# A change to a kernel

A Trainium2 kernel in raw Bass. Each change is traced through the code before it is run; then its result is given, and at the end why.

## The inputs

From the reference program:

~~~python
D_MODEL = 1024
BATCH = 1
SEQ = 512
DEPTH = 1
MIX_WIDTH = D_MODEL
ATTN_WIDTH = D_MODEL // 2
GDN_WIDTH = MIX_WIDTH - ATTN_WIDTH
DIFF_HEAD_DIM = 128
DIFF_QK_DIM = DIFF_HEAD_DIM // 2
DIFF_HEADS = ATTN_WIDTH // DIFF_HEAD_DIM
ATTN_BLOCK = 128
GDN_HEAD_DIM = 128
GDN_HEADS = GDN_WIDTH // GDN_HEAD_DIM
CONV_WIDTH = 4
GDN_CHUNK = 64
IN_COLS = 3 * ATTN_WIDTH + 4 * GDN_WIDTH + 2 * GDN_HEADS
N_KEYS = 128
N_EXPERTS = N_KEYS * N_KEYS
PEER_HEADS = 8
PEER_TOPK = 16
PEER_KEY_DIM = 256
PEER_HALF = PEER_KEY_DIM // 2
PEER_BLOCK = 128
MOD_CHUNKS = 6
NORM_EPS = 1e-6
NEG_INF = -1e30
kernel_name = "hymba_diffattn_gdn_peer_layer"
_drawn_inputs = setup_inputs
def setup_inputs(seed: int = 0) -> dict:
    key = jax.random.key(seed)
    ks = jax.random.split(key, 24)
    D = D_MODEL
    def nrm(k, shape, scale):
        return jax.random.normal(k, shape, jnp.float32) * scale
    dt = jnp.exp(jax.random.uniform(ks[10], (DEPTH, GDN_HEADS), jnp.float32,
                                    minval=math.log(1e-3), maxval=math.log(1e-1)))
    return {
        "x": nrm(ks[0], (BATCH, SEQ, D), 1.0),
        "c": nrm(ks[1], (BATCH, D), 1.0),
        "w_mod": nrm(ks[2], (DEPTH, D, MOD_CHUNKS * D), 0.5 * D ** -0.5),
        "b_mod": nrm(ks[3], (DEPTH, MOD_CHUNKS * D), 0.01),
        "pre_mix_gain": 1.0 + nrm(ks[4], (DEPTH, D), 0.02),
        "post_mix_gain": 1.0 + nrm(ks[5], (DEPTH, D), 0.02),
        "pre_ffn_gain": 1.0 + nrm(ks[6], (DEPTH, D), 0.02),
        "post_ffn_gain": 1.0 + nrm(ks[7], (DEPTH, D), 0.02),
        "w_in": nrm(ks[8], (DEPTH, D, IN_COLS), D ** -0.5),
        "conv_w": nrm(ks[9], (DEPTH, CONV_WIDTH, 3 * GDN_WIDTH), CONV_WIDTH ** -0.5),
        "a_log": jnp.log(jax.random.uniform(ks[11], (DEPTH, GDN_HEADS), jnp.float32,
                                             minval=1.0, maxval=16.0)),
        "dt_bias": dt + jnp.log(-jnp.expm1(-dt)),
        "lambda_q1": nrm(ks[12], (DEPTH, DIFF_QK_DIM), 0.1),
        "lambda_k1": nrm(ks[13], (DEPTH, DIFF_QK_DIM), 0.1),
        "lambda_q2": nrm(ks[14], (DEPTH, DIFF_QK_DIM), 0.1),
        "lambda_k2": nrm(ks[15], (DEPTH, DIFF_QK_DIM), 0.1),
        "attn_norm_gain": 1.0 + nrm(ks[16], (DEPTH, DIFF_HEAD_DIM), 0.02),
        "gdn_norm_gain": 1.0 + nrm(ks[17], (DEPTH, GDN_HEAD_DIM), 0.02),
        "w_out": nrm(ks[18], (DEPTH, MIX_WIDTH, D), MIX_WIDTH ** -0.5),
        "w_query": nrm(ks[19], (DEPTH, D, PEER_HEADS * PEER_KEY_DIM), D ** -0.5),
        "sub_keys": nrm(ks[20], (DEPTH, PEER_HEADS, 2, N_KEYS, PEER_HALF), PEER_HALF ** -0.5),
        "expert_down": nrm(ks[21], (DEPTH, N_EXPERTS, D), D ** -0.5),
        "expert_up": nrm(ks[22], (DEPTH, N_EXPERTS, D), D ** -0.5),
    }
def setup_inputs(seed=0):
    import zlib
    import numpy as np
    out = dict(_drawn_inputs(seed))
    spreads = {}
    factors = {'post_ffn_gain': 8.0, 'lambda_q2': 4.591, 'gdn_norm_gain': 3.018}
    for name, (base, spread) in spreads.items():
        noise = np.random.default_rng([zlib.crc32(name.encode()), seed]).standard_normal(out[name].shape)
        drawn = base * np.exp(spread * noise) if base else spread * noise
        out[name] = __import__('jax').numpy.asarray(drawn.astype(out[name].dtype))
    for name, factor in factors.items():
        out[name] = (out[name] * factor).astype(out[name].dtype)
    return out
~~~

## The kernel

This version passes the check below. Parts that the changes do not touch are left out, as marked.

~~~python
import math
from contextlib import ExitStack
import concourse.bass as bass
from concourse import mybir
F32 = mybir.dt.float32
F32R = mybir.dt.float32r
BF16 = mybir.dt.bfloat16
I32 = mybir.dt.int32
U32 = mybir.dt.uint32
ALU = mybir.AluOpType
ACT = mybir.ActivationFunctionType
AX_X = mybir.AxisListType.X
P = 128
D = 1024
SEQ = 512
KD = D // P
NB = SEQ // P
# ... lines 18 to 30 left out
T_VA, T_Z, T_KQ, T_GDN, T_OUT, T_QUERY = 0, 4, 8, 16, 28, 36
# ... lines 32 to 57 left out
    half, r = divmod(m, 24)
    return (3 * half + r % 2, r // 2) if r < 16 else (3 * half + 2, r - 16)
def build(nc, x, c, mod_tiles, mod_bias_col, gain_cols, in_tiles,
# ... lines 61 to 66 left out
    with ExitStack() as ctx:
        def sem(name):
            return ctx.enter_context(nc.semaphore(name))
# ... lines 70 to 87 left out
        gate_m = at("gate_m", [P, D], F32)
# ... lines 89 to 96 left out
        xn = at("xn", [P, NB, D], F32)
# ... lines 98 to 104 left out
        xs2 = at("xs2", [P, NB, D], F32, cursor[0] - 4 * D * 4)
# ... lines 106 to 152 left out
        def out_weights(n):
            if n >= T_QUERY - 2:
                return ((whi_x, wlo_x), (whi_y, wlo_y))[n - (T_QUERY - 2)]
# ... lines 156 to 173 left out
        rstd = small[:, 8:12]
        ssq2 = small[:, 32:40]
        asm = small[:, 40:52].rearrange("p (s v) -> p s v", s=2)
        rx = small[:, 56:60]
# ... lines 178 to 192 left out
        bank = [ctx.enter_context(nc.psum_tensor(f"bank{i}", [P, 512], F32)) for i in range(8)]
        cursor[0] = phase
        S = at("S", [P, NB, 2 * PH, P], F32)
# ... lines 196 to 246 left out
        s_used = sem("split_used")
# ... lines 248 to 259 left out
        s_msq = sem("mean_square")
        s_rt = sem("root")
# ... lines 262 to 286 left out
        s_l2n = sem("qk_normed")
        s_lam = sem("lambda_sums_then_gdn_rows")
        s_lame = sem("lambda_exp_then_gdn_rows_exp")
        s_sc = sem("attn_scores")
        s_mx = sem("attn_max")
        s_ex = sem("attn_exp")
        s_pd = sem("attn_diff")
        s_pt = sem("attn_transposed")
        s_ptc = sem("attn_transposed_copied")
        s_av = sem("attn_values")
        s_oa = sem("attn_out_copied")
        s_gB = sem("gdn_decay_spread")
        s_gc = sem("gdn_cumsum")
        s_gcc = sem("gdn_cumsum_copied")
        s_row = sem("gdn_decay_rows")
        s_du = [sem("gdn_decay_args"), sem("gdn_decay_args_transposed")]
        s_de = sem("gdn_decay_exp")
        s_kg = sem("gdn_grams")
        s_tc = sem("inv_T_transpose_copied")
        s_tm = sem("inv_T_updated")
        s_tr = sem("inv_T_transposed")
        s_L = sem("gdn_L")
        s_LT = sem("gdn_L_transposed")
        s_LTc = sem("gdn_LT_copied")
        s_t0 = sem("inv_first_T")
        s_vt = sem("gdn_vk_transposed")
        s_vtd = sem("gdn_qk_and_vk_scaled")
        s_lm = sem("inv_masked")
        s_pp = sem("inv_P")
        s_pc = sem("inv_P_copied")
        s_tt = sem("inv_update")
        s_td = sem("inv_T_ready")
        s_uw = sem("gdn_uw")
        s_uwc = sem("gdn_uw_copied")
        s_t1 = sem("inv_first_T_transposed")
        s_qg = sem("q_decayed")
        s_car = sem("scan_state_decayed")
        s_osq = sem("gdn_head_squares")
        s_asq = sem("attn_head_squares_then_roots")
        s_ams = sem("attn_mean_squares_then_inverse_roots")
        s_ona = sem("attn_heads_normed")
        s_wS = sem("scan_wS")
        s_vn = sem("scan_vnew")
        s_kv = sem("scan_kv")
        s_qkv = sem("scan_outputs")
        s_st = sem("scan_state")
        s_oc = sem("scan_out_copied")
        s_oms = sem("head_mean_squares")
        s_omr = sem("head_roots")
        s_on = sem("heads_normed")
        s_oT = sem("o_transposed")
        s_ohi = sem("o_hi")
        s_olo = sem("o_lo")
        s_xr = sem("x_again_landed")
        s_rx = sem("x1_inverse_root")
        s_yg = sem("y_gated")
        s_x1 = [sem(f"x1_ready{b}") for b in range(NB)]
        s_x1o = sem("x1_stored")
        s_key = sem("keys_landed")
        s_qT = sem("query_copied")
        s_qs = sem("key_scores")
        s_S = sem("key_scores_copied")
        s_act = sem("gelu_done")
        s_ast = [sem(f"act_stored{i}") for i in range(2)]
        s_best = sem("topk_best")
        s_gexp = sem("topk_exp")
        s_zm = sem("zeros_made")
        s_zst = sem("gate_cells_zeroed")
        s_mrg = sem("merged_gates_ready")
        s_sct = [sem(f"gate_groups_scattered{i}") for i in range(2)]
        s_ain, AIN0 = s_modl[0:4], 16 * 7
        s_gin, GIN0 = s_modl[4:8], 16 * 5
        s_cf = sem("coef_ready")
        s_chi = sem("coef_hi")
        s_clo = sem("coef_lo")
        s_x1l = sem("x1_landed")
        s_idx = sem("sparse_picks_ready")
        s_asp = [sem(f"picked_acts_landed{i}") for i in range(2)]
        s_csp = sem("picked_coefs_ready")
        s_rowl = [sem(f"picked_row_pair_landed{i}") for i in range(ROWS // 2)]
# ... lines 367 to 372 stand in the diff
        s_out = sem("out_stored")
        def mod_slot(m):
            if m < 16:
                return modr[:, m % 8, :], s_modl[m % 8], 16 * (m // 8 + 1)
            if m < 24:
                return modx[:, m % 4, :], s_modl[m % 4], 16 * (m // 4 - 1)
            count = (m - 24) // 8 + (5 if m % 8 < 4 else 3)
            return (modz[m % 8][:] if m < 40 else modf[:, m % 8, :]), s_modl[m % 8], 16 * count
        def raw_wait(eng, n):
            eng.wait_ge(s_raw[n % RAW], 16 * (n // RAW + 1))
        block = ctx.enter_context(nc.Block())
        @block.sync
        def _(sp):
            dq = sp.dma_start
            dq(c_row[:], c.partition_broadcast(P)).then_inc(s_crow, 16)
            for b in range(NB):
                dq(xn[:, b, :], x[b]).then_inc(s_x, 16)
            for dst, src in [(gaincol[:], gain_cols), (modbcol[:], mod_bias_col), (baw[:], ba_w)]:
                dq(dst, src).then_inc(s_c, 16)
            def load_mod(m):
                if m == 16:
                    sp.wait_ge(s_xT, KD)
                if 8 <= m < 16:
                    sp.wait_ge(s_modu, m - 7)
                if 20 <= m < 24:
                    sp.wait_ge(s_modu, m - 3)
                if m == 24:
                    sp.wait_ge(s_av, H * NB)
                if 26 <= m < 40:
                    sp.wait_ge(s_uw, NB)
                if 32 <= m < 40:
                    sp.wait_ge(s_modu, m - 7)
                dst, landed, _ = mod_slot(m)
                dq(dst, mod_tiles[m]).then_inc(landed, 16)
            def load_raw(n, src):
                if n >= RAW:
                    sp.wait_ge(s_lo, n - RAW + 1)
                dq(raw[:, n % RAW, :], src).then_inc(s_raw[n % RAW], 16)
            for m in range(16):
                load_mod(m)
                if m % 4 == 3:
                    for n in (m // 2 - 1, m // 2):
                        load_raw(n, in_tiles[4 * (n % 2) + n // 2])
            for dst, src in [(mrow[:, 0:48], conv_col),
                             (hgain, head_gain_cols),
                             (alog4, a_log.partition_broadcast(P)),
                             (dt4, dt_bias.partition_broadcast(P)),
                             (lam_in, lambdas.partition_broadcast(P))]:
                dq(dst, src).then_inc(s_hc, 16)
            for n in range(T_KQ, T_OUT):
                for m in range(2 * n, min(2 * n + 2, 24)):
                    load_mod(m)
                load_raw(n, in_tiles[n])
            for n in range(4):
                load_raw(T_OUT + n, out_tiles[n])
            gate_cells = gate_flat[0:CELLS].rearrange("(p q) -> p q", p=P)
            sp.wait_ge(s_zm, 1)
            for q in range(TD * P // (NB * SEQ)):
                dq(gate_cells[:, q * NB * SEQ:(q + 1) * NB * SEQ], zeros[:]).then_inc(s_zst, 16)
            for m in range(24, 32):
                load_mod(m)
            for n in range(4, 8):
                load_raw(T_OUT + n, out_tiles[n])
                for m in range(2 * n + 24, 2 * n + 26):
                    load_mod(m)
            sp.wait_ge(s_on, NB)
            for b in range(NB):
                dq(xn[:, b, :], x[b]).then_inc(s_xr, 16)
            for n in range(4):
                load_raw(T_QUERY + n, query_tiles[n])
            for b in range(NB):
                sp.wait_ge(s_x1[b], 1)
                dq(x1_dram[b], xn[:, b, :]).then_inc(s_x1o, 16)
            sp.wait_ge(s_hlo, 2 * KD)
            sp.wait_ge(s_x1o, 16 * NB)
            dq(keys[:], keys_t).then_inc(s_key, 16)
            for n in range(4, 16):
                load_raw(T_QUERY + n, query_tiles[n])
            for n in range(AHEAD):
                load_raw(T_DOWN + n, expert_tiles[n])
# ... lines 453 to 496 left out
            for b in FINISH:
                for half in range(2):
                    if b == FINISH[-1] or half == 0:
                        sp.wait_ge(s_yo[b], half + 1)
                    if b == FINISH[-1]:
                        w = slice(half * 512, (half + 1) * 512)
# ... lines 503 to 507 left out
        def _(pool):
# ... lines 509 to 536 left out
            lows(T_KQ, T_OUT)
# ... lines 538 to 544 left out
            for n in range(T_OUT, T_OUT + 2):
# ... lines 546 to 552 left out
            for n in range(T_OUT + 2, T_QUERY):
# ... lines 554 to 557 left out
            lows(T_QUERY, T_DOWN)
# ... lines 559 to 602 left out
        def _(act):
            sc = nc.scalar
            def hi(n):
                raw_wait(act, n)
                if n >= T_DOWN:
                    sc.copy(whi4[:, n % WSLOT, :], raw[:, n % RAW, :]).then_inc(s_hi, 1)
                    return
                if n >= SPLIT:
                    act.wait_ge(s_used, n - SPLIT + 1)
                sc.copy(whi[:, n % SPLIT, :], raw[:, n % RAW, :]).then_inc(s_hi, 1)
# ... lines 613 to 615 left out
            sc.activation(rx[:, 0:1], eps_t, ACT.Sqrt)
            act.wait_ge(s_x, 16 * NB)
            for b in range(2):
                sc.activation(qkvT[:, 0:2, :], xn[:, b, :].rearrange("p (a n) -> p a n", a=2),
# ... lines 620 to 622 left out
            sc.activation(rstd, ssq, ACT.Sqrt, scale=1.0 / D, bias=eps_t).then_inc(s_rt, 1)
            act.wait_ge(s_rst, 1)
            for b in range(2):
                last = sc.mul(xn[:, b, :], xn[:, b, :], rstd[:, b:b + 1])
# ... lines 627 to 642 left out
            hi(0)
# ... lines 644 to 649 left out
            hi(1)
# ... lines 651 to 653 left out
            hi(2)
            h_made(2)
            h_made(3)
            hi(3)
            for q in range(2, 4):
                h_made(2 * q)
                h_made(2 * q + 1)
                hi(2 * q)
                hi(2 * q + 1)
# ... lines 663 to 678 left out
            hi(T_KQ)
            act.wait_ge(s_used, T_KQ - 1)
            for b in range(NB):
                sc.copy(va[:, b, :], bank[b][:]).then_inc(s_nat, 1)
            hi(T_KQ + 1)
            act.wait_ge(s_used, T_KQ)
            for b in range(NB):
                sc.activation(zs[:, b, :], bank[4 + b][:], ACT.Silu).then_inc(s_nat, 1)
            def kq_copy(n):
                act.wait_ge(s_used, n + 1)
# ... lines 689 to 691 left out
            hi(T_KQ + 2)
            kq_copy(T_KQ)
            hi(T_KQ + 3)
# ... lines 695 to 717 left out
            for s in range(T_OUT - SLOT0):
                hi(SLOT0 + s + 2)
# ... lines 720 to 764 left out
            act.wait_ge(s_conv, 12)
            def silu_v(h):
                last = sc.activation(qkvT[:, 8 + h, :], qkvT[:, 8 + h, :], ACT.Silu)
                if h == H - 1:
                    last.then_inc(s_silu, 1)
            def head_squares(b, g0, junk):
                for g in range(g0, g0 + H):
                    last = sc.activation(junk[:, b, (g % H) * HD:(g % H + 1) * HD],
                                         onat[:, b, g * HD:(g + 1) * HD], ACT.Square,
                                         accum_out=o_ms[:, 8 * b + g:8 * b + g + 1])
                return last
            for n in range(6 * NB):
                t = n % NB
                act.wait_ge(s_pp, n + 1)
                if n >= NB:
                    act.wait_ge(s_tt, n - NB + 1)
                if n < 5 * NB:
                    sc.copy(PM[:, t, :], bank[t % 2][:]).then_inc(s_pc, 1)
                else:
                    sc.copy(PM[CJ:P, t, 0:H * CJ], bank[t % 2][CJ:P, 0:H * CJ]).then_inc(s_pc, 1)
                if n in V_STEPS:
                    silu_v(V_STEPS.index(n))
                if n in ASQ_STEPS:
                    b = ASQ_STEPS.index(n)
                    act.wait_ge(s_oa, H * NB)
                    last = head_squares(b, 0, vbeta)
                    if b == NB - 1:
                        last.then_inc(s_asq, 1)
                if n == 11:
                    act.wait_ge(s_ams, 1)
                    sc.activation(heads(0), heads(0), ACT.Sqrt).then_inc(s_asq, 1)
                if 2 <= n < 5 * NB + 2:
                    m = n - 2
                    act.wait_ge(s_tr, m + 1)
                    sc.copy(TT[:, m % NB, :], bank[4 + m % 2][:]).then_inc(s_tc, 1)
            for t in range(NB):
                act.wait_ge(s_uw, t + 1)
                if t == 0:
                    act.wait_ge(s_qg, 1)
                sc.copy(u[:, t, :], bank[2 * (t % 2)][:])
                sc.copy(wT[:, t, :], bank[2 * (t % 2) + 1][:]).then_inc(s_uwc, 1)
            def gate_copy(g):
                act.wait_ge(s_gsp, g + 1)
                for half in range(2):
                    last = sc.copy((gate_m, gate_f)[g][:, half * 512:(half + 1) * 512],
                                   bank[GATE_BANK[g] + half][:])
                last.then_inc(s_gate, 1)
            def o_rounded(k):
                act.wait_ge(s_oT, k + 1)
                sc.activation(o_hi(k), bank[6 + k % 2][:], ACT.Identity,
                              scale=hgain[:, k // 4:k // 4 + 1]).then_inc(s_ohi, 1)
            o_rounded(0)
            o_rounded(1)
            gate_copy(0)
            for c in range(NCH):
                act.wait_ge(s_qkv, c + 1)
                sc.copy(onat[:, c, 512:1024], bank[2 + c % 2][:]).then_inc(s_oc, 1)
                if c < 2:
                    o_rounded(2 + c)
                act.wait_ge(s_oc, c + 1)
                head_squares(c, H, TT).then_inc(s_osq, 1)
                for n in (c - 1, c) if c == NCH - 1 else (c - 1,):
                    if n >= 0:
                        act.wait_ge(s_oms, n + 1)
                        rows = o_ms[:, 8 * n + 4:8 * n + 8]
                        sc.activation(rows, rows, ACT.Sqrt).then_inc(s_omr, 1)
            for k in range(4, KD):
                if k in (4, 6):
                    hi(T_OUT + k // 2)
                o_rounded(k)
            def y_square(b, half):
                return sc.activation(osq[:, (2 * b + half) * 512:(2 * b + half + 1) * 512],
                                     bank[4 * half + b][:], ACT.Square,
                                     accum_out=ssq2[:, 2 * b + half:2 * b + half + 1])
            for n in range(T_OUT + 4, T_QUERY):
                raw_wait(act, n)
                if n < T_OUT + 6:
                    act.wait_ge(s_used, n - SPLIT + 1)
                sc.copy(out_weights(n)[0][:], raw[:, n % RAW, :].rearrange("p (a n) -> p a n", a=2)
                        ).then_inc(s_hi, 1)
# ... lines 845 to 871 stand in the diff
                act.wait_ge(s_used, T_QUERY + n + 1)
                if n >= 2:
                    act.wait_ge(s_qs, n - 1)
                sc.copy(qTs[:, n % 2, :], bank[n % 4][:]).then_inc(s_qT, 1)
                hi(T_QUERY + n + 2)
            def hi_of_down(i, j, t0):
                n = T_DOWN + 3 + t0 + j
                act.wait_ge(s_raw[n % RAW], i * 16 + 16 * (n // RAW + 1))
                sc.copy(whi4[:, n % WSLOT, :], raw[:, n % RAW, :]).then_inc(s_hi, 1)
            def gelu_of(i, j, t0, guarded=True):
                act.wait_ge(s_used, i * 4 + (T_DOWN + t0 + j + 1))
                if guarded:
                    act.wait_ge(s_ast[j % 2], i * 32 + 16 * ((t0 + j) // 2))
                sc.activation(aout[:, j % 2, :], bank[DOWN_BANK[j]][:], ACT.Gelu).then_inc(s_act, 1)
            def down_tiles(t0, count):
                with act.Fori(0, count // 4) as i:
                    for j in range(4):
                        hi_of_down(i, j, t0)
                        gelu_of(i, j, t0)
            def picked_exp(b):
                act.wait_ge(s_best, b + 1)
                sc.activation(pick[:, 2, :], best[:].rearrange("p h k -> p (h k)"),
                              ACT.Exp).then_inc(s_gexp, 1)
            hi(T_DOWN + 2)
            for j in range(4):
                hi_of_down(0, j, 0)
                gelu_of(0, j, 0, j >= 2)
            at_tile = 4
            for b in range(NB):
                down_tiles(at_tile, BEST[b] - 1 - at_tile)
                at_tile = BEST[b] - 1
                picked_exp(b)
            down_tiles(at_tile, GATE_TILE - at_tile)
            gate_copy(1)
            down_tiles(GATE_TILE, N_TILES - 4 - GATE_TILE)
            def round_coef(t, j):
                act.wait_ge(s_cf, t + 1)
                sc.copy(chi[:, j % WSLOT, :], coef[:, j % WSLOT, :]).then_inc(s_chi, 1)
            for j in range(4):
                hi_of_down(0, j, N_TILES - 4)
                gelu_of(0, j, N_TILES - 4)
                if j >= 1:
                    round_coef(j - 1, j - 1)
            def up_ahead(t, i, j, more):
                if more:
                    act.wait_ge(s_used, t + T_UP)
                    round_coef(t + 3, j + 3)
                    n = T_UP + 3 + j
                    act.wait_ge(s_raw[n % RAW], i * 16 + 16 * (n // RAW + 1))
                    sc.copy(whi4[:, n % WSLOT, :], raw[:, n % RAW, :]).then_inc(s_hi, 1)
            with act.Fori(0, N_TILES // 4 - 1) as i:
                for j in range(4):
                    up_ahead(i * 4 + j, i, j, True)
            up_ahead(N_TILES - 4, N_TILES // 4 - 1, 0, True)
            def out_square(b, half):
                w = slice(half * 512, (half + 1) * 512)
                return sc.activation(yo[:, b, w], ysp[:, w] if b == NG else bank[2 * b + half][:],
                                     ACT.Square, accum_out=ssq2[:, 2 * b + half:2 * b + half + 1])
            for n, b in enumerate(FINISH):
                for half in range(2):
                    if b < NG:
                        act.wait_ge(s_yb, NB - 1 + 2 * b + half + 1)
                    elif half == 0:
                        act.wait_ge(s_axpy, PICKS)
                    last = out_square(b, half)
                last.then_inc(s_yq, 1)
                act.wait_ge(s_ym, NB + n + 1)
                sc.activation(rstd[:, b:b + 1], rstd[:, b:b + 1], ACT.Sqrt).then_inc(s_yr, 1)
        @block.tensor
        def _(pe):
            mm = nc.tensor.matmul
            def split_wait(n):
                pe.wait_ge(s_lo, n + 1)
            def column_tile(slot, out_bank, h_low=None, whi=whi, wlo=wlo):
                for k in range(KD):
                    if h_low is not None:
                        pe.wait_ge(s_hlo, h_low + k + 1)
                    w = slice(k * P, (k + 1) * P)
                    mm(out_bank[:], whi[:, slot, w], act_hi[:, k, :], start=(k == 0), stop=False)
                    mm(out_bank[:], whi[:, slot, w], act_lo[:, k, :], start=False, stop=False)
                    last = mm(out_bank[:], wlo[:, slot, w], act_hi[:, k, :], start=False,
                              stop=(k == KD - 1))
                last.then_inc(s_used, 1)
            def natural_tile(slot, q, banks, block_done=None, a_hi=lambda k: act_hi[:, k, :],
                             a_lo=lambda k: act_lo[:, k, :], scan_copied=False):
                for b in range(NB):
                    if scan_copied and b == 2:
                        pe.wait_ge(s_oc, NCH)
                    for kk in range(2):
                        k = 2 * q + kk
                        w = slice(kk * 512, (kk + 1) * 512)
                        a = slice(b * P, (b + 1) * P)
# ... lines 964 to 969 left out
                last.then_inc(s_used, 1)
# ... lines 971 to 976 left out
            for k in range(KD):
                for b in range(NB):
                    last = nc.tensor.transpose(bank[k][:, b * P:(b + 1) * P],
                                               xn[:, b, k * P:(k + 1) * P], ident[:])
# ... lines 981 to 1003 left out
            def scores(i):
# ... lines 1005 to 1013 left out
                for m in range(2):
                    r = slice(m * QK, (m + 1) * QK)
# ... lines 1016 to 1046 left out
            for s in range(T_OUT - SLOT0):
# ... lines 1048 to 1063 left out
            def blk(t):
                return slice(t * P, (t + 1) * P)
            def hs(h):
                return slice(h * HD, (h + 1) * HD)
# ... lines 1068 to 1246 left out
            def out_tile(n):
                split_wait(n)
                pe.wait_ge(s_olo, 2 * (n - T_OUT) + 2)
                natural_tile(n % SPLIT, n % 4, bank[0:4], None, o_hi, o_lo, n == T_OUT)
            for n in range(T_OUT, T_OUT + 2):
                out_tile(n)
                for k in range(2 * (n - T_OUT) + 4, 2 * (n - T_OUT) + 6):
                    head_transposes(k)
            for n in range(T_OUT + 2, T_OUT + 4):
                out_tile(n)
            for b in range(NB):
                for q in range(4):
                    n = T_OUT + 4 + q
# ... lines 1260 to 1268 left out
                    if b == NB - 1:
                        last.then_inc(s_used, 1)
                if b < NB - 1:
                    last.then_inc(s_yb, 1)
            pe.wait_ge(s_xs, NB)
            pe.wait_ge(s_xs1, 1)
            for k in range(KD):
# ... lines 1276 to 1280 left out
                for b in range(NB):
                    last = nc.tensor.transpose(bank[4 + k % 4][:, blk(b)], xs2[:, b, blk(k)], ident[:])
# ... lines 1283 to 1293 left out
            for n in range(17):
                if n < 16:
                    split_wait(T_QUERY + n)
# ... lines 1297 to 1320 left out
            def up_half(j, b, half, start, stop):
                a = blk(b)
                w = slice(half * 512, (half + 1) * 512)
# ... lines 1324 to 1330 left out
            def up_tile(t, j, start):
# ... lines 1332 to 1338 left out
                last.then_inc(s_used, 1)
# ... lines 1340 to 1346 left out
            for b in range(NG):
                for half in range(2):
# ... lines 1349 to 1353 left out
                    last.then_inc(s_yb, 1)
        @block.vector
        def _(dve):
            v = nc.vector
            tt, ts, stt = v.tensor_tensor, v.tensor_scalar, v.scalar_tensor_tensor
# ... lines 1359 to 1391 left out
            def mod_columns(half, k0, k1):
                v.drain()
                w = slice(k0, k1)
# ... lines 1395 to 1397 left out
                stt(out=acol[:, half, w], in0=acol[:, half, w], scalar=1.0, in1=gaincol[:, half, w],
# ... lines 1399 to 1413 left out
            for b in range(2, NB):
                v.tensor_tensor_reduce(out=qkvT[:, 2 * b:2 * b + 2, :].rearrange("p a n -> p (a n)"),
                                       in0=xn[:, b, :], in1=xn[:, b, :], scale=1.0, scalar=0.0, op0=ALU.mult,
                                       op1=ALU.add, accum_out=ssq[:, b:b + 1]).then_inc(s_xsd, 1)
            dve.wait_ge(s_c, 16 * 3)
            for q in range(4):
                for m in range(4 * q, 4 * q + 4):
                    mod_tile(m)
                    if m == 0:
                        dve.wait_ge(s_rt, 1)
                        v.reciprocal(rstd, rstd).then_inc(s_rst, 1)
                        v.drain()
                        for b in range(2, NB):
                            last = ts(xn[:, b, :], xn[:, b, :], rstd[:, b:b + 1], None, ALU.mult)
# ... lines 1428 to 1443 left out
            def conv(n):
                dve.wait_ge(s_used, T_GDN + n + 1)
# ... lines 1446 to 1448 left out
                for j in (2, 1, 0):
                    s = 3 - j
                    v.drain()
                    last = stt(out=o[:, s:], in0=ps[:, 0:SEQ - s], scalar=conv_w[:, n, j:j + 1],
# ... lines 1453 to 1474 left out
            stt(out=g16(G_AY), in0=g16(G_Y), scalar=-1.0, in1=g16(G_Y), op0=ALU.mult,
# ... lines 1476 to 1478 left out
            stt(out=g16(G_SP), in0=g16(G_Y), scalar=0.0, in1=g16(G_SP), op0=ALU.max, op1=ALU.add)
            v.drain()
            v.reciprocal(g16(G_BETA), g16(G_BETA))
            stt(out=th(g16(G_LOG)), in0=th(g16(G_SP)), scalar=-1.0,
                in1=alog4.unsqueeze(1).to_broadcast([P, NB, H]), op0=ALU.mult, op1=ALU.mult)
            def biased(i):
                h, b = divmod(i, NB)
                n = (b + 1) * P
                if b == 0:
                    stt(out=bias[:, h % 2, :], in0=rel[:], scalar=-(2.0 ** (-8.0 * (h + 1) / H)),
# ... lines 1489 to 1499 left out
            def difference(i):
# ... lines 1501 to 1508 left out
                stt(out=pr[:, i % 2, 0, 0:n], in0=pr[:, i % 2, 1, 0:n], scalar=a[:, 1:2],
# ... lines 1510 to 1518 left out
            for s in range(T_OUT - SLOT0):
# ... lines 1520 to 1523 left out
                if SLOT0 + s == T_OUT - 1:
                    dve.wait_ge(s_used, T_OUT)
                    decay_spread()
                    attn_out(s - 2)
                if T_GDN <= SLOT0 + s < T_OUT:
# ... lines 1529 to 1535 left out
            for t in range(NB):
                dve.wait_ge(s_row, t + 1)
                row = by_head(bank[ROW_BANK[t]][:])
                for out, m, ready in ((LM, M_NOT_STRICT, s_du[0]), (QKT, M_NOT_U, s_du[1])):
                    for h in range(H):
                        last = stt(out=out[:, t, h * HD:(h + 1) * HD], in0=row[:, h, :],
# ... lines 1542 to 1548 left out
            def qk_normed(n):
                dve.wait_ge(s_l2e, n + 1)
                c = L2_ORDER[n]
                stt(out=qkvT[:, c, :], in0=qkvT[:, c, :], scalar=HD ** -0.5 if c < 4 else 1.0,
                    in1=l2r[:, c, :], op0=ALU.mult, op1=ALU.mult).then_inc(s_l2n, 1)
            def first_level(t):
                dve.wait_ge(s_kg, t + 1)
                dve.wait_ge(s_de, t + 1)
                for h in range(H):
                    w = slice(h * HD, (h + 1) * HD)
                    last = stt(out=LM[:, t, w], in0=LM[:, t, w],
# ... lines 1560 to 1601 left out
                dve.wait_ge(s_tt, 5 * NB + t + 1)
                ts(by_head(TT[0:CJ, t, :])[:, :, CJ:HD],
                   bank[2 + t % 2][0:CJ, 0:H * CJ].rearrange("p (h n) -> p h n", h=H), -1.0, None,
                   ALU.mult).then_inc(s_td, 1)
            for n in range(5 * NB):
                updated(n)
                if n in QK_STEPS:
                    decayed_qk(QK_STEPS.index(n))
                if n in VK_STEPS:
                    if n == VK_STEPS[0]:
                        dve.wait_ge(s_asq, 1)
                        ts(heads(0), heads(0), 1.0 / HD, EPS, ALU.mult, ALU.add).then_inc(s_ams, 1)
                    scaled_vk(VK_STEPS.index(n))
                if n == VK_STEPS[3]:
                    dve.wait_ge(s_asq, 2)
                    v.reciprocal(heads(0), heads(0))
                if n + NB < 5 * NB:
                    v.drain()
                    masked(n + NB)
            for t in range(NB):
                joined(t)
            for b in range(NB):
                o = by_head(onat[:, b, 0:512])
                tt(o, o, o_ms[:, 8 * b:8 * b + 4].unsqueeze(2).to_broadcast([P, H, P]),
                   ALU.mult).then_inc(s_ona, 1)
            def mean_squares(t):
                dve.wait_ge(s_osq, t + 1)
                rows = o_ms[:, 8 * t + 4:8 * t + 8]
                ts(rows, rows, 1.0 / HD, EPS, ALU.mult, ALU.add).then_inc(s_oms, 1)
            def gated_heads(t):
                dve.wait_ge(s_osq, t + 1)
                o = onat[:, t, 512:1024]
                tt(o, o, zs[:, t, :], ALU.mult)
            def normed_heads(t):
                dve.wait_ge(s_omr, t + 1)
                rows = o_ms[:, 8 * t + 4:8 * t + 8]
                o = onat[:, t, 512:1024]
                v.reciprocal(rows, rows)
                v.drain()
                tt(by_head(o), by_head(o), rows.unsqueeze(2).to_broadcast([P, H, P]),
                   ALU.mult).then_inc(s_on, 1)
            def o_remainder(k):
                dve.wait_ge(s_ohi, k + 1)
                stt(out=o_lo(k), in0=bank[6 + k % 2][:], scalar=hgain[:, k // 4:k // 4 + 1],
                    in1=o_hi(k).bitcast(F32), op0=ALU.mult, op1=ALU.subtract).then_inc(s_olo, 1)
            for m in range(24, 26):
                mod_tile(m)
            dve.wait_ge(s_uwc, NB)
            for c in range(NCH):
                dve.wait_ge(s_wS, c + 1)
                tt(vnew[:], u[:, c, :], bank[0][:], ALU.subtract).then_inc(s_vn, 1)
                if c == 0:
                    o_remainder(0)
                if c >= 1:
                    mean_squares(c - 1)
                if c < NCH - 1:
                    dve.wait_ge(s_car, c + 1)
                    dve.wait_ge(s_kv, c + 1)
                    tt(state[:], carried, bank[1][:], ALU.add).then_inc(s_st, 1)
                if c < NCH - 1:
                    o_remainder(c + 1)
                if c >= 1:
                    gated_heads(c - 1)
                if c >= 2:
                    normed_heads(c - 2)
            normed_heads(NB - 2)
            mean_squares(NB - 1)
            gated_heads(NB - 1)
            normed_heads(NB - 1)
            for k in range(4, KD):
                o_remainder(k)
            for m in range(26, 40):
                mod_tile(m)
            mod_columns(1, 0, KD)
            def block_mean(b):
                dve.wait_ge(s_yq, b + 1)
                tt(rstd[:, b:b + 1], ssq2[:, 2 * b:2 * b + 1], ssq2[:, 2 * b + 1:2 * b + 2], ALU.add)
                v.drain()
                ts(rstd[:, b:b + 1], rstd[:, b:b + 1], 1.0 / D, EPS, ALU.mult, ALU.add).then_inc(s_ym, 1)
            def block_root(b):
# ... lines 1682 to 1702 stand in the diff
                dve.wait_ge(s_xT, KD + k + 2)
                if k >= 4:
                    v.drain()
                ts(hfl2[:, (k + 1) % 4, :], bank[4 + (k + 1) % 4][:], acol[:, 1, k + 1:k + 2], bcol[:, 1, k + 1:k + 2],
                   ALU.mult, ALU.add).then_inc(s_hfo, 1)
                low(1, k, hfl2)
                low(1, k + 1, hfl2)
            dve.wait_ge(s_x1o, 16 * NB)
            for n in range(16):
                dve.wait_ge(s_qs, n + 1)
                v.tensor_copy(S[:, :, n, :], bank[4 + n % 2][:].rearrange("p (b n) -> p b n", b=NB)
                              ).then_inc(s_S, 1)
            split = [T_DOWN + 2]
            def splits(count):
                for _ in range(count):
                    n = split[0]
                    dve.wait_ge(s_hi, n + 1)
                    tt(wlo4[:, n % WSLOT, :], raw[:, n % RAW, :], whi4[:, n % WSLOT, :].bitcast(F32),
                       ALU.subtract).then_inc(s_lo, 1)
                    split[0] += 1
            def top16(lists, between):
                half = len(lists) // 2
                def maxima(part, w):
                    for vals, _, src in part:
                        v.max(vals[:, w], src)
                def places(part, w):
                    for vals, idx, src in part:
                        v.max_index(idx[:, w], vals[:, w], src)
                def struck(part):
                    for vals, _, src in part:
                        v.match_replace(out=src, in_to_replace=vals[:, 0:8], in_values=src,
                                        imm_value=LOWEST)
                first, second = slice(0, 8), slice(8, 16)
                maxima(lists, first)
                splits(between[0])
                v.drain()
                places(lists[:half], first)
                splits(between[1])
                places(lists[half:], first)
                splits(between[2])
                v.drain()
                struck(lists[:half])
                splits(between[3])
                struck(lists[half:])
                splits(between[4])
                v.drain()
                maxima(lists, second)
                splits(between[5])
                v.drain()
                places(lists[:half], second)
                splits(between[6])
                places(lists[half:], second)
                splits(between[7])
            def sparse_picks():
                ts(idx_row[:], esp[:], float(N_TILES * P), None, ALU.add)
                ts(idx_act[:], esp[:], float(SEQ), tokcol[:, NG:NB], ALU.mult, ALU.add)
                v.tensor_copy(gsp[:], pick[:, 2, :]).then_inc(s_idx, 1)
            def merge(b):
                for k in range(0, PICKS, 8):
                    v.max_index(first_u[:, k:k + 8], esp[:, k:k + 8], esp[:])
                ts(cell[:], esp[:], float(TD), tokcol[:, b:b + 1], ALU.mult, ALU.add)
                ts(spare[:], iotaN[:], float(P), tokcol[:, b:b + 1], ALU.mult, ALU.add)
                v.drain()
                v.tensor_copy(first_f[:], first_u[:])
                stt(out=spare[:], in0=spare[:], scalar=float(CELLS + b * P * (PICKS - 1)), in1=cell[:],
                    op0=ALU.add, op1=ALU.subtract)
                v.drain()
                tt(first_f[:], first_f[:], iotaN[:], ALU.not_equal)
                v.drain()
                tt(spare[:], spare[:], first_f[:], ALU.mult)
                v.drain()
                tt(idx_cell[:, b, :], cell[:], spare[:], ALU.add)
                junk = cand[:].rearrange("p h n -> p (h n)").rearrange("p (k n) -> p k n", n=P)
                for k in range(PICKS):
                    if k % 16 == 0:
                        v.drain()
                    last = stt(out=junk[:, k % 16, :], in0=esp[:], scalar=esp[:, k:k + 1], in1=pick[:, 2, :],
                               op0=ALU.is_equal, op1=ALU.mult, accum_out=merged[:, b, k:k + 1])
                    if k % MGROUP == MGROUP - 1:
                        last.then_inc(s_mrg, 1)
                    if k % 16 == 15:
                        splits(1)
            def retrieve(b):
# ... lines 1786 to 1819 left out
                stt(out=esp[:], in0=pick[:, 0, :], scalar=float(P), in1=pick[:, 1, :],
# ... lines 1821 to 1854 left out
            def add_row(k):
                q = k // APICK
                if k % APICK == 0:
                    w = slice(k, k + APICK)
# ... lines 1859 to 1865 left out
                else:
                    stt(out=ysp[:], in0=rows[:, k % ROWS, :], scalar=c, in1=ysp[:], op0=ALU.mult,
# ... lines 1868 to 1888 left out
            def finish(n):
                b = FINISH[n]
                dve.wait_ge(s_yq, NB + n + 1)
                tt(rstd[:, b:b + 1], ssq2[:, 2 * b:2 * b + 1], ssq2[:, 2 * b + 1:2 * b + 2], ALU.add)
                v.drain()
                ts(rstd[:, b:b + 1], rstd[:, b:b + 1], 1.0 / D, EPS, ALU.mult, ALU.add).then_inc(s_ym, 1)
                dve.wait_ge(s_yr, NB + n + 1)
                v.reciprocal(rstd[:, b:b + 1], rstd[:, b:b + 1])
                v.drain()
                for half in range(2):
                    w = slice(half * 512, (half + 1) * 512)
                    stt(out=yo[:, b, w], in0=ysp[:, w] if b == NG else bank[2 * b + half][:],
                        scalar=rstd[:, b:b + 1], in1=gate_f[:, w], op0=ALU.mult, op1=ALU.mult)
# ... lines 1902 to 1960 left out
~~~

## The check

Each version is built for the chip and then run in the instruction-level simulator with its race detector on. The run must end, and the outputs must be finite and agree with the reference within bounds. A version can fail by a data race, a semaphore race, a deadlock, NaN or inf, wrong values, a read of memory that it has not written, or a refusal by the build. The simulator fills memory that was never written with NaN and refuses most reads of bytes that still belong to an earlier tile.

## Change 1, to the kernel above

~~~diff
--- before.py
+++ after.py
@@ -367,6 +367,7 @@
         s_axpy = sem("picked_row_added")
         s_yb = sem("y_block_done")
         s_yq = sem("y_squares")
+        s_yqa = sem("y_first_half_squares")
         s_ym = sem("y_mean_square")
         s_yr = sem("y_root")
         s_yo = [sem(f"out_ready{b}") for b in range(NB)]
@@ -845,27 +846,30 @@
                 if n == T_OUT + 5:
                     act.wait_ge(s_used, T_OUT + 4)
                     for b in range(NB):
-                        y_square(b, 0)
+                        y_square(b, 0).then_inc(s_yqa, 1)
             def x1_scale(b):
                 act.wait_ge(s_rx, b + 1)
                 sc.mul(xs2[:, b, :], xn[:, b, :], rx[:, b:b + 1]).then_inc(s_xs, 1)
+            def x1_sqrt(b):
+                act.wait_ge(s_msq, b + 1)
+                sc.activation(rx[:, b:b + 1], rx[:, b:b + 1], ACT.Sqrt).then_inc(s_rt, 1)
             for b in range(NB):
                 if b < NB - 1:
                     act.wait_ge(s_yb, b + 1)
                 else:
                     act.wait_ge(s_used, T_QUERY)
                 y_square(b, 1).then_inc(s_yq, 1)
+                if b >= 1:
+                    x1_sqrt(b - 1)
                 act.wait_ge(s_ym, b + 1)
                 sc.activation(rstd[:, b:b + 1], rstd[:, b:b + 1], ACT.Sqrt).then_inc(s_yr, 1)
-                if b == NB - 1:
-                    hi(T_QUERY)
+                if b >= 1:
+                    x1_scale(b - 1)
                 act.wait_ge(s_x1[b], 1)
                 sc.activation(osq[:, b * D:(b + 1) * D], xn[:, b, :], ACT.Square,
                               accum_out=ssq[:, b:b + 1]).then_inc(s_ssq, 1)
-                act.wait_ge(s_msq, b + 1)
-                sc.activation(rx[:, b:b + 1], rx[:, b:b + 1], ACT.Sqrt).then_inc(s_rt, 1)
-                if b < NB - 1:
-                    x1_scale(b)
+            x1_sqrt(NB - 1)
+            hi(T_QUERY)
             hi(T_QUERY + 1)
             shifted(1, hfl2)
             for n in range(16):
@@ -1682,21 +1686,31 @@
                 dve.wait_ge(s_yr, b + 1)
                 v.reciprocal(rstd[:, b:b + 1], rstd[:, b:b + 1])
                 v.drain()
-            for b in range(NB):
-                block_mean(b)
-                block_root(b)
-                if b == 0:
-                    dve.wait_ge(s_xr, 16 * NB)
-                for half in range(2):
-                    w = slice(half * 512, (half + 1) * 512)
-                    stt(out=xs2[:, b, w], in0=bank[4 * half + b][:], scalar=rstd[:, b:b + 1],
-                        in1=gate_m[:, w], op0=ALU.mult, op1=ALU.mult)
-                v.drain()
-                tt(xn[:, b, :], xn[:, b, :], xs2[:, b, :], ALU.add).then_inc(s_x1[b], 1)
+            def y_by_gate(b, half):
+                w = slice(half * 512, (half + 1) * 512)
+                tt(xs2[:, b, w], bank[4 * half + b][:], gate_m[:, w], ALU.mult)
+            def x1_mean(b):
                 dve.wait_ge(s_ssq, 3 + b)
                 ts(rx[:, b:b + 1], ssq[:, b:b + 1], 1.0 / D, EPS, ALU.mult, ALU.add).then_inc(s_msq, 1)
+            def x1_root(b):
                 dve.wait_ge(s_rt, 2 + b)
                 v.reciprocal(rx[:, b:b + 1], rx[:, b:b + 1]).then_inc(s_rx, 1)
+            for b in range(NB):
+                dve.wait_ge(s_yqa, b + 1)
+                y_by_gate(b, 0)
+            dve.wait_ge(s_xr, 16 * NB)
+            for b in range(NB):
+                if b >= 1:
+                    x1_mean(b - 1)
+                block_mean(b)
+                y_by_gate(b, 1)
+                if b >= 1:
+                    x1_root(b - 1)
+                block_root(b)
+                stt(out=xn[:, b, :], in0=xs2[:, b, :], scalar=rstd[:, b:b + 1], in1=xn[:, b, :],
+                    op0=ALU.mult, op1=ALU.add).then_inc(s_x1[b], 1)
+            x1_mean(NB - 1)
+            x1_root(NB - 1)
             v.drain()
             ts(xs2[:, NB - 1, :], xn[:, NB - 1, :], rx[:, NB - 1:NB], None, ALU.mult).then_inc(s_xs1, 1)
             for k in range(0, KD, 2):
~~~

### Trace

**Step 1. Hunks in order.**
- A semaphore `s_yqa` is added.
- ACT: each `y_square(b, 0)` (banks 0-3) now increments `s_yqa`.
- ACT: a helper `x1_sqrt(b)` holds the `s_msq` wait and the `s_rt` increment. It runs for b-1 inside trip b, and for block 3 after the loop.
- ACT: `x1_scale(b - 1)` runs in trip b, before the `s_x1[b]` wait. `hi(T_QUERY)` moves behind the loop.
- DVE: `y_by_gate(b, half)` writes `xs2[:, b, w] = bank * gate_m`. The first halves run after `s_yqa`, before the `s_xr` wait.
- DVE: the final sum is one `stt` reading `xs2`, `rstd` and `xn`, and writing `xn`. `x1_mean` and `x1_root` are delayed by one block.

**Step 2. Deadlock by hand, first trips.**
ACT after the first halves has `s_yqa` = 4.
- Trip 0 on ACT: `s_yb` ≥ 1, `s_yq` = 1, wait `s_ym` ≥ 1. DVE: `block_mean(0)` waits for `s_yq` 1 and makes `s_ym` 1, `y_by_gate(0,1)`, then `block_root(0)` waits for `s_yr` 1. ACT gives it, then waits for `s_x1[0]`. DVE's `stt` gives it. ACT raises `s_ssq` to 3.
- Trip 1 on DVE: `x1_mean(0)` waits `s_ssq` ≥ 3 and makes `s_msq` 1. `block_mean(1)` waits `s_yq` ≥ 2. ACT in trip 1 gives `s_yq` 2 before it waits for `s_msq` 1, then makes `s_rt` 2 and waits for `s_ym` 2. DVE makes `s_ym` 2, and `x1_root(0)` waits `s_rt` ≥ 2 and makes `s_rx` 1. ACT makes `s_yr` 2, then `x1_scale(0)` waits `s_rx` ≥ 1. DVE does not wait for the scale; it takes `s_yr` 2 and gives `s_x1[1]`.

No cycle appears in these trips.

**Step 3. Last trip and tail.**
Trip 3 on ACT: `s_used` ≥ T_QUERY, `s_yq` 4, `x1_sqrt(2)` waits `s_msq` 3 and gives `s_rt` 4, `s_ym` 4, `s_yr` 4, `x1_scale(2)` on `s_rx` 3, then `s_x1[3]` and `s_ssq` 6. DVE's tail `x1_mean(3)` waits 3 + 3 = 6 and makes `s_msq` 4. ACT's `x1_sqrt(3)` makes `s_rt` 5, and `x1_root(3)` waits 2 + 3 = 5. Every value is met exactly. `x1_scale` runs for 0, 1 and 2, which is the old count of three, so PE's `pe.wait_ge(s_xs, NB)` sees the same total. `s_xs1` still comes from DVE.

**Step 4. Can the later `hi(T_QUERY)` starve anyone?**
Between its old and new place ACT waits for `s_rx` 3, `s_x1[3]` and `s_msq` 4, all made by DVE from ACT values of step 3. Of the printed DVE lines there, none waits on `s_hi` or `s_lo`. The pool engine's `lows(T_QUERY, T_DOWN)` starts later. PE needs the query split only at `split_wait(T_QUERY + n)`, after the transposes. SP may stand in `load_raw` on `s_lo`, but x was reloaded earlier in SP's order, and its x1 stores are needed only at `s_x1o`, further on. `hi` order on ACT is unchanged: T_QUERY-1, T_QUERY, T_QUERY+1.

**Step 5. Banks.**
Does DVE read bank b while PE or ACT uses it? `act.wait_ge(s_used, T_OUT + 4)` puts the first-half squares after PE's four `out_tile` calls into `bank[0:4]`. DVE reads bank b after `s_yqa` ≥ b+1, so after ACT's read of that bank, while ACT may be in bank b+1. PE's later out tiles belong to banks 4-7 by `bank[4 * half + b]` in `y_square`; their matmul lines are left out. For half 1, DVE reads bank 4+b after `s_yq` ≥ b+1, so ACT has finished there and PE, whose signal was `s_yb` (`s_used` for b = 3), is done with that bank. PE's next writes to banks 4-7 wait for `s_xs1`, behind all DVE reads. Its query products in banks 0-3 come later still. No collision follows.

**Step 6. Is `gate_m` ready for the earlier read?**
`gate_copy(0)` stands before the scan loop on ACT, long before the squares that raise `s_yqa`. The Trainium skill's PSUM page calls the ScalarE queue strict FIFO, and the increment fires on instruction completion. So `s_yqa` ≥ 1 covers `gate_m`, as `s_yq` did before.

**Step 7. Same-engine hazards on DVE.**
The Trainium skill's Vector engine page says that the pipeline flush does not protect a same-engine read after write. The `stt` reads `xs2[:, b, 512:]` written by `y_by_gate(b, 1)`, and `rstd` written by the reciprocal. `block_root` ends in `v.drain()`, after both, and the first half is older still. `x1_root` sits before that drain too. `rx[:, b]` goes DVE, ACT, DVE through `s_msq` and `s_rt`. In `block_mean` the drain stands between the add and the scale. In the tail, `v.drain()` follows `x1_root(3)` and precedes the `ts` that reads `rx` and `xn`.

**Step 8. Sharing of `xs2` and `xn` between engines.**
ACT writes `xs2[:, b-1]` after `s_rx` ≥ b, and DVE's `stt` of block b-1 precedes that `x1_root` in its queue, its completion already seen through `s_x1[b-1]`. DVE then writes only blocks b and up. The `stt` updates `xn` in place at equal elements. SP's store and ACT's square read it after `s_x1[b]`. The reload is covered by `s_xr`, which precedes the first `stt`.

**Step 9. Does early writing of `xs2` strike something living underneath?**
`xs2` is laid at `cursor[0] - 4 * D * 4`, over something whose line is left out. Formerly block 0 was written after `s_yq` ≥ 1 and block 3 only after PE's last out tile. Now all four first halves are written while PE still reads `o_hi`, `o_lo` and weights for the later out tiles. If the bytes were such operands, block 0's old write would already have met reads for blocks 1-3; only the higher blocks' bytes stay open. If they were `osq`, the new order still works: `y_square(b, 0)` precedes `s_yqa`, `y_square(b, 1)` touches the other half before `s_yq`, and the x1 square follows `s_x1[b]` and precedes the scale. The printed lines cannot settle the remaining cases.

**Step 10. Legality and values.**
`tt` takes one PSUM and one SBUF input, and `stt` is all SBUF fp32 from full partitions. (y·gate)·rstd + x equals the old expression up to rounding. One more semaphore is added; the total cannot be formed from the printed lines. `s_yqa` has one incrementing engine and one waiting engine, with rising counts 1..4.

**Step 11. Weighing.**
No printed line yields a fault. The riskiest new access is `y_by_gate(b, 0)`, writing `xs2` before the second-half products exist. Its source and gate are closed by `dve.wait_ge(s_yqa, b + 1)`; its destination rests on a left-out layout, where a data race would be the failure. The forecast is a pass.

Verdict before the run: it passes the check (chance of passing: 79 in 100).

### Result

The version passed the check.

## Why change 1 passed

A near version failed with a data race:

~~~text
PsumBankConflict: PSUM bank conflict (core 0): DVE READ(bank0) and the earlier Activation READ(bank0) both use PSUM bank 0, partitions 0-31, and nothing orders them: the earlier instruction is Activation instruction #290 and engine DVE is only synchronized with Activation instructions through #287.
Prior Instruction I-3561 : ACT Activation wait:S[split_used]>=32 out=[dt.float32@osq_74_set:[[4096, 128], [1, 512]], dt.float32@small_54_set+32:[[64, 128], [1, 1]]] in=[dt.float32@bank0_set:[[512, 128], [1, 512]], 0, 1, 0] func=ActivationFunctionType.Square 
[cut]
~~~

From that version to this one:

~~~diff
--- before.py
+++ after.py
@@ -368,4 +368,5 @@
         s_yb = sem("y_block_done")
         s_yq = sem("y_squares")
+        s_yqa = sem("y_first_half_squares")
         s_ym = sem("y_mean_square")
         s_yr = sem("y_root")
@@ -846,5 +847,5 @@
                     act.wait_ge(s_used, T_OUT + 4)
                     for b in range(NB):
-                        y_square(b, 0)
+                        y_square(b, 0).then_inc(s_yqa, 1)
             def x1_scale(b):
                 act.wait_ge(s_rx, b + 1)
@@ -1695,17 +1696,13 @@
                 dve.wait_ge(s_rt, 2 + b)
                 v.reciprocal(rx[:, b:b + 1], rx[:, b:b + 1]).then_inc(s_rx, 1)
-            dve.wait_ge(s_used, T_OUT + 4)
             for b in range(NB):
+                dve.wait_ge(s_yqa, b + 1)
                 y_by_gate(b, 0)
             dve.wait_ge(s_xr, 16 * NB)
             for b in range(NB):
-                if b < NB - 1:
-                    dve.wait_ge(s_yb, b + 1)
-                else:
-                    dve.wait_ge(s_used, T_QUERY)
-                y_by_gate(b, 1)
                 if b >= 1:
                     x1_mean(b - 1)
                 block_mean(b)
+                y_by_gate(b, 1)
                 if b >= 1:
                     x1_root(b - 1)
~~~

The easiest place to break is the early bank read in `y_by_gate(b, 0)`. ACT's `y_square(b, 0)` and DVE's `y_by_gate(b, 0)` both read `bank[b]`, and both become possible once PE finishes the four first out tiles. In the near version both engines waited only on `s_used` at `T_OUT + 4`, which is 28 + 4 = 32. That ordered each engine after PE but not against the other.

The message names Activation #290, waiting `split_used` >= 32, with function Square, reading bank0 and accumulating into `small` at 32, the first column of `ssq2`. That is `y_square(0, 0)`. The DVE instruction is cut off; it is likely `y_by_gate(0, 0)`.

Here the square carries `.then_inc(s_yqa, 1)` and DVE runs `dve.wait_ge(s_yqa, b + 1)` first, so ACT's read of bank b has completed. For the second half, `y_by_gate(b, 1)` now follows `block_mean(b)`, whose `dve.wait_ge(s_yq, b + 1)` covers `y_square(b, 1)`; the near version ran it before, behind PE's signal alone.

The deciding rule is in the message and on the PSUM skill page: two engines may not use one bank and quadrant unordered, reads against reads included. The page reports the collision as measured on trn2; neither version's chip run is shown (not run).

The trace in hindsight. The forecast was right. Step 5 decided it: it put DVE's read of bank b behind `s_yqa` at b+1 and the second-half read behind `s_yq` at b+1, the two orders the near version lacks. The recount agrees: `s_ssq` reaches 6, `s_msq` 4, `s_rt` 5, and three scales run on ACT. Step 9 rested on the left-out layout under `xs2`; the pass settles for the simulator that the early writes strike nothing live, and likewise the deadlock doubts of steps 2 to 4. Step 5's account of PE's matmuls into banks 4-7 and step 10's semaphore total also leaned on left-out lines.

To carry over. When a change makes a second engine read a PSUM bank earlier, check that it waits for the other reader's completion and not only for the matmul that filled the bank. Two reads of one bank and quadrant by ScalarE and VectorE need an order too.
